# A change to a kernel

A Trainium2 kernel in Tile. Each change is traced through the code before it is run; then its result is given, and at the end why.

## The inputs

From the reference program:

~~~python
D_MODEL = 1024
BATCH = 1
SEQ = 1024
DEPTH = 1
D_SSM = 512
SSM_GROUP = 16
N_SSM_GROUPS = D_SSM // SSM_GROUP
SSM_STATE = 64
D_ATTN = D_MODEL - D_SSM
HEAD_DIM = 64
N_Q_HEADS = D_ATTN // HEAD_DIM
N_KV_HEADS = 2
Q_PER_KV = N_Q_HEADS // N_KV_HEADS
KV_DIM = N_KV_HEADS * HEAD_DIM
D_IN = D_SSM + D_ATTN + 2 * KV_DIM
WINDOW = 128
BLOCK = 128
N_BUCKETS = 32
MAX_DISTANCE = 128
D_FF = 2816
CONV_WIDTH = 3
N_MOD = 6
EPS = 1e-6
NEG_INF = -1e30
GRID_W = 64
CTX_LEN = 256
HG_DK = 128
HG_WIDTH = D_MODEL // 2
HG_HEADS = HG_WIDTH // HG_DK
HG_CHUNK = 64
SC_WIDTH = D_MODEL // 4
SC_TAPS = 3
SG_WIDTH = D_MODEL // 4
SG_HEADS = 4
SG_HEAD_DIM = SG_WIDTH // SG_HEADS
SG_CHUNK = 128
MIX_WIDTH = HG_WIDTH + SC_WIDTH + SG_WIDTH
HG_STATE_COLS = 3 * HG_WIDTH
IN_COLS = 5 * HG_WIDTH + 3 * SC_WIDTH + 2 * SG_WIDTH
ALPHA = (2 * DEPTH) ** 0.25
BETA = (8 * DEPTH) ** -0.25
TINY = 1e-30
O_Q = 3 * HG_WIDTH
O_G = 4 * HG_WIDTH
O_SC = 5 * HG_WIDTH
O_SG = O_SC + 3 * SC_WIDTH
def setup_inputs(seed=0):
    out = dict(first_inputs(seed))
    for name, value in second_inputs(seed + 1).items():
        if name != "x":
            out[name + "_2"] = value
    return out
def setup_inputs(seed=0):
    import zlib
    import numpy as np
    out = dict(_drawn_inputs(seed))
    spreads = {}
    factors = {'norm1_w': 3.841,
     'lam_re': 64.0,
     'lam_im': 29.76,
     'log_dt': 35.008,
     'ssm_b_re': 41.672,
     'ssm_b_im': 42.84,
     'ssm_c_re': 43.432,
     'ssm_c_im': 40.272,
     'b_glu': 8.0,
     'q_norm_w': 8.0,
     'k_norm_w': 8.0,
     'sinks': 173.711,
     'out_norm_ssm': 4.94,
     'out_norm_attn': 5.012,
     'norm2_w': 3.887,
     'conv_b': 8.0,
     'ctx_2': 85.911,
     'c_ctx_2': 5.48,
     'hg_norm_g_2': 2.819,
     'sg_ln_g_2': 2.716}
    for name, (base, spread) in spreads.items():
        noise = np.random.default_rng([zlib.crc32(name.encode()), seed]).standard_normal(out[name].shape)
        drawn = base * np.exp(spread * noise) if base else spread * noise
        out[name] = jnp.asarray(drawn.astype(out[name].dtype))
    for name, factor in factors.items():
        out[name] = (out[name] * factor).astype(out[name].dtype)
    return out
~~~

## The kernel

This version passes the check below. Parts that the changes do not touch are left out, as marked.

~~~python
import math
from contextlib import ExitStack
from itertools import cycle
import numpy as np
import concourse.bass as bass
import concourse.tile as tile
from concourse import mybir
F32 = mybir.dt.float32
F32R = mybir.dt.float32r
I32 = mybir.dt.int32
U8 = mybir.dt.uint8
AF = mybir.ActivationFunctionType
ALU = mybir.AluOpType
AX = mybir.AxisListType
P = 128
D = 1024
L = 1024
KT = D // P
NT = L // P
DFF = 2816
NF = DFF // P
PLAIN = 3
EPS = 1e-6
ALPHA = 2.0 ** 0.25
LEVELS = (64, 32, 16, 8, 4, 2, 1)
NEG = -1e30
LN_TINY = math.log(1e-30)
# ... lines 28 to 32 left out
MAGIC = 12582912.0
PI_LO = 3.1415925
COLS = [
# ... lines 36 to 42 left out
COL_AT = {}
# ... lines 44 to 47 left out
NCOL = _o
ROWS = ["bm2", "bm5", "ab2", "ab5", "ln1_g", "ln1_b", "ln2_g", "ln2_b", "sg", "sinks"]
class Net:
    def __init__(self, tc, es, ins, out):
        self.tc, self.nc, self.es, self.a, self.out = tc, tc.nc, es, ins, out
        pool = lambda name, **kw: es.enter_context(tc.tile_pool(name=name, bufs=1, **kw))
        self.cst = pool("cst")
        self.sm = pool("sm")
        self.act = pool("act")
        self.dr = pool("dr", space=bass.MemoryType.DRAM)
        self.w = pool("w")
        self.rawp = pool("raw", side="right")
        self.turn = False
        self.psctx, self.psn = {}, {}
    def col(self, name, i=0, n=1):
        o, _ = COL_AT[name]
        return self.cols[:, o + i:o + i + n]
    def pool(self, es, name, side=None):
        kw = {} if side is None else {"side": side}
        return es.enter_context(self.tc.tile_pool(name=name, bufs=1, **kw))
    def psum(self, layer=0, **roles):
        for k in sorted(self.psctx, reverse=True):
            if k >= layer:
                self.psctx.pop(k).close()
        self.psctx[layer] = es = self.es.enter_context(ExitStack())
        for r, n in roles.items():
            self.psn[r] = cycle([es.enter_context(self.tc.tile_pool(name=f"ps_{r}{j}", bufs=1, space=bass.MemoryType.PSUM))
                                 for j in range(n)])
    def pt(self, role, *shape):
        if callable(role):
            return role(*shape)
        n = 1024 if role.isupper() else 512
        return next(self.psn[role]).tile(list(shape) or [P, n], F32, tag=role, name="ps_" + role, bufs=1)
    def small(self, role, n=1, bufs=3):
        return self.sm.tile([P, n], F32, tag=role, name=role, bufs=bufs)
    def rstd(self, ss, scale):
        nc = self.nc
        nc.vector.tensor_scalar(ss, ss, scale, EPS, op0=ALU.mult, op1=ALU.add)
        nc.gpsimd.tensor_tensor(ss, ss, self.mhalf[:, 0:ss.shape[1]], op=ALU.pow)
    def raw(self, src, third=None):
        if third is None:
            t = self.rawp.tile([P, 1024], F32, tag="wr", name="wr", bufs=2)
        else:
            t = third.tile([P, 1024], F32, tag="wr3", name="wr", bufs=1)
        self.nc.sync.dma_start(t, src)
        return t
    def piece(self, src, row=None, ext=None):
        nc = self.nc
        pool, n, x = (self.w, 4, "") if ext is None else (*ext, "x")
        raw = self.raw(src)
        hi = pool.tile([P, 1024], F32R, tag="wh" + x, name="wh", bufs=n)
        lo = pool.tile([P, 1024], F32R, tag="wl" + x, name="wl", bufs=n)
        if row is not None:
            nc.vector.tensor_tensor(row[0](raw), row[0](raw), row[1], op=ALU.mult)
        self.split(hi, lo, raw)
        return hi, lo
    def split(self, hi, lo, x):
        self.nc.scalar.copy(hi, x)
        self.turn = not self.turn
        (self.nc.gpsimd if self.turn else self.nc.vector).tensor_sub(lo, x, hi.bitcast(F32))
    def split_on(self, eng, hi, lo, x):
        self.nc.scalar.copy(hi, x)
        return eng.tensor_sub(lo, x, hi.bitcast(F32))
    def gate_row(self, i):
        t = self.rawp.tile([P, D], F32, tag="grow", name="grow", bufs=1)
        self.nc.sync.dma_start(t, self.gates[i].partition_broadcast(P))
        return t
    def mm3(self, out, terms):
        n = 3 * len(terms)
        i = 0
        for lh, ll, rh, rl in terms:
            for a, b in ((lh, rh), (lh, rl), (ll, rh)):
                self.nc.tensor.matmul(out, a, b, start=i == 0, stop=i == n - 1)
                i += 1
    def new_act(self):
        return tuple(self.act.tile([P, KT, 512], F32R, tag="a16", name="a16", bufs=4) for _ in range(2))
    def gemm_T(self, out, w, src, kts=KT):
        self.mm3(out, [(w[0][:, k * P:(k + 1) * P], w[1][:, k * P:(k + 1) * P], src[0][:, k], src[1][:, k])
                       for k in range(kts)])
    def gemm_tok(self, out, ws, n, src, j, order=None):
        kk = 1024 // n
        w = lambda k, i: ws[k // kk][i][:, (k % kk) * n:(k % kk) * n + n]
        sl = slice(j * P, (j + 1) * P)
        self.mm3(out, [(src[0][:, k, sl], src[1][:, k, sl], w(k, 0), w(k, 1))
                       for k in order or range(len(ws) * kk)])
    def setup(self):
        nc, a = self.nc, self.a
        self.cols = self.cst.tile([P, NCOL], F32, name="cols")
        nc.sync.dma_start(self.cols, a["cols"])
        self.ident = self.cst.tile([P, P], F32, name="ident")
        nc.sync.dma_start(self.ident, a["ident"])
        self.ones = self.cst.tile([P, P], F32, name="ones")
        nc.vector.memset(self.ones, 1.0)
        self.mhalf = self.cst.tile([P, 32], F32, name="mhalf")
        nc.vector.memset(self.mhalf, -0.5)
        self.half = self.cst.tile([P, 1], F32, name="half")
        nc.vector.memset(self.half, 0.5)
        self.cact = self.cst.tile([P, 24], F32, name="cact")
# ... lines 146 to 149 left out
        self.gates = self.dr.tile([4, D], F32, name="gates")
        self.mods = {}
    def mod_col(self, name, half, acc, bias, role, plus_one=False, gain=None):
# ... lines 153 to 158 left out
        if name not in self.mods:
            self.mods[name] = self.cst.tile([P, KT], F32, name=f"mod_{name}")
        t = self.mods[name][:, 4 * half:4 * half + 4]
        nc.vector.tensor_add(t, ps, self.col(bias, 4 * half, 4))
        if plus_one:
            nc.vector.tensor_scalar(t, t, 1.0, None, op0=ALU.add)
        if gain is not None:
            nc.vector.tensor_mul(t, t, self.col(gain, 4 * half, 4))
    def mod_row(self, i, half, acc, bias, role):
        nc = self.nc
        r = ROWS.index(bias)
        sl = slice(half * 512, half * 512 + 512)
        b = self.sm.tile([1, 512], F32, tag="mrow", name="mrow", bufs=1)
        nc.sync.dma_start(b, self.a["rows"][r:r + 1, sl])
        ps = self.pt(role, 1, 512)
        nc.tensor.matmul(ps, self.ones[:, 0:1], acc, start=True, stop=True)
        nc.vector.tensor_add(b, b, ps)
        nc.sync.dma_start(self.gates[i:i + 1, sl], b)
    def mod_gate1(self, pool):
        nc = self.nc
        accs = [pool.tile([P, 512], F32, tag="pp", name="macc", bufs=2) for _ in range(2)]
        for k in range(KT):
            t = pool.tile([P, D], F32, tag="sb", name="mw", bufs=3)
            nc.sync.dma_start(t, self.a["w_mod"][k * P:(k + 1) * P, 2 * D:3 * D])
            s = self.cact[:, k:k + 1]
            for half, acc in enumerate(accs):
                th = t[:, half * 512:half * 512 + 512]
                if half:
                    nc.scalar.mul(th if k else acc, th, s)
                    if k:
                        nc.gpsimd.tensor_add(acc, acc, th)
                elif k == 0:
                    nc.vector.tensor_scalar(acc, th, s, None, op0=ALU.mult)
                else:
                    nc.vector.scalar_tensor_tensor(acc, th, s, acc, op0=ALU.mult, op1=ALU.add)
        return accs
    MODS_OUT = [("w_mod", 3, [0], "sh2", "bm3"), ("w_mod", 4, [0], "sc2", "bm4")]
    MODS_UP = [("w_mod", 5, 0, 1, "bm5"), ("ada_w", 0, 1, "sh_a", "ab0"), ("ada_w", 0, 2, "sh_a", "ab0"),
               ("ada_w", 1, 1, "sc_a", "ab1"), ("ada_w", 1, 2, "sc_a", "ab1")]
    MODS_DOWN = [("ada_w", 2, 1, 2, "ab2"), ("ada_w", 3, 1, "sh_b", "ab3"), ("ada_w", 4, 1, "sc_b", "ab4")]
    MODS_OUT2 = [("ada_w", 5, [1], 3, "ab5")]
    def mod_put(self, to, half, acc, bias, vec, role):
        if isinstance(to, int):
            self.mod_row(to, half, acc, bias, role)
        else:
            self.mod_col(to + ("c" if vec == 2 else ""), half, acc, bias, role, plus_one=to.startswith("sc"),
                         gain="norm2" if to == "sc2" else None)
    def mods_out(self, pool, plan, role):
        nc, v = self.nc, self.nc.vector
        for w, part, (vec,), to, bias in plan:
            accs = [pool.tile([P, 512], F32, tag="hT", name="macc", bufs=2) for _ in range(2)]
            for k in range(KT):
                t = pool.tile([P, D], F32, tag="xn", name="xn", bufs=4)
# ... lines 212 to 222 left out
    def mod_half(self, w, part, vec, half, acc, pool):
        nc, v = self.nc, self.nc.vector
        def load(k):
            t = pool.tile([P, 512], F32, tag="mw", name="mw", bufs=2)
            nc.sync.dma_start(t, self.a[w][k * P:(k + 1) * P, part * D + half * 512:part * D + half * 512 + 512])
            return t
        t = load(0)
        for k in range(KT):
            yield
# ... lines 232 to 236 left out
            if k < KT - 1:
                t = load(k + 1)
    def mods_up(self, role):
        for w, part, vec, to, bias in self.MODS_UP:
            for half in range(2):
                acc = self.mpool.tile([P, 512], F32, tag="macc", name="macc", bufs=1)
                yield from self.mod_half(w, part, vec, half, acc, self.mpool)
                self.mod_put(to, half, acc, bias, vec, role)
    def mods_down(self, accs, pool):
        self.sums = []
        for w, part, vec, to, bias in self.MODS_DOWN:
            for half in range(2):
                acc = accs[:, len(self.sums)]
                self.sums.append((to, half, acc, bias, vec))
                yield from self.mod_half(w, part, vec, half, acc, pool)
    def mods_end(self, ps):
        for j, (to, half, acc, bias, vec) in enumerate(self.sums):
            self.mod_put(to, half, acc, bias, vec,
                         lambda m, n: ps[0:m, 0:n] if n > 4 else ps[0:m, 4 * j:4 * j + 4])
    def moments(self, x, bn=None):
        nc = self.nc
        first = 0 if bn is None else 1
        if bn is None:
            bn = self.sm.tile([P, 2, 6], F32, tag="bn", name="bn", bufs=4)
        for h in range(first, 2):
            nc.vector.bn_stats(bn[:, h], x[:, h * 512:(h + 1) * 512])
        mv = self.small("mv", 2)
        nc.vector.bn_aggr(mv, bn)
        self.rstd(mv[:, 1:2], 1.0)
        return mv[:, 0:1], mv[:, 1:2]
# ... lines 267 to 281 left out
    def norm_affine(self, x, g, b, bn=None):
        m, r = self.moments(x, bn)
        self.nc.vector.scalar_tensor_tensor(x, x, m, g, op0=ALU.subtract, op1=ALU.mult)
        self.nc.vector.scalar_tensor_tensor(x, x, r, b, op0=ALU.mult, op1=ALU.add)
    def transpose_mod(self, tiles, act, scale, shift, htile, j0=0, role="tp"):
# ... lines 287 to 290 left out
        for i, k0 in enumerate(range(0, KT, kk)):
            if not groups:
                pair = self.pt(role[i % 2] if isinstance(role, tuple) else role), htile()
                groups = [[t[:, c:c + 512].rearrange("p (k n) -> p k n", k=kk) for t in pair]
# ... lines 295 to 309 left out
    def pipe(self, *stages):
        def done(i):
            for j in range(i, i + 1 if i < NT - 1 else NT + len(stages) - 1):
                for k, stage in enumerate(stages):
                    if 0 <= j - k < NT:
                        stage(j - k)
        return done
    def exp_acc(self, pool, out, x, n):
        v = self.nc.vector
        tl = lambda i: pool.tile([P, n], F32, tag=f"e{n}_{i}", name="e", bufs=1)
        y, nf, q, s = tl(0), tl(1), tl(2), tl(3)
        si = pool.tile([P, n], I32, tag=f"ei{n}", name="ei", bufs=1)
# ... lines 322 to 332 left out
    def sincos(self, pool, sn, cs, th, n):
        v = self.nc.vector
        tl = lambda i: pool.tile([P, n], F32, tag=f"sc{n}_{i}", name="sc", bufs=1)
# ... lines 336 to 346 left out
    def cmul(self, eng, outr, outi, ar, ai, br, bi, t0, t1, conj=False):
        eng.tensor_tensor(t0, ar, br, op=ALU.mult)
        eng.tensor_tensor(t1, ai, bi, op=ALU.mult)
        eng.tensor_tensor(outr, t0, t1, op=ALU.add if conj else ALU.subtract)
        eng.tensor_tensor(t0, ai, br, op=ALU.mult)
        eng.tensor_tensor(t1, ar, bi, op=ALU.mult)
        eng.tensor_tensor(outi, t0, t1, op=ALU.subtract if conj else ALU.add)
    def s5_small(self, pool):
        self.s5_buf = lambda r: pool.tile([P, 1152 if r == "C" else 1024], F32, tag="s5" + r, name="s5" + r, bufs=1)
        nc, v = self.nc, self.nc.vector
        s = self.s5 = {}
        tl = lambda n, w=16: s.setdefault(n, pool.tile([P, w], F32, name=f"s5_{n}"))
# ... lines 359 to 361 left out
        s["d"] = pool.tile([16, 32], F32, name="s5_d")
# ... lines 363 to 372 left out
        pw = s["pw"] = pool.tile([P, 2, 9, 16], F32, name="s5_pw")
# ... lines 374 to 377 left out
        t0 = pool.tile([P, 4, 16], F32, name="s5_t0")
        t1 = pool.tile([P, 4, 16], F32, name="s5_t1")
# ... lines 380 to 401 left out
    def s5_tables(self, pool, q):
# ... lines 403 to 406 left out
        raw = pool.tile([P, 4, 4, 16], F32, tag="s5raw", name="s5raw", bufs=1)
# ... lines 408 to 410 left out
        bb = pool.tile([P, 2, 4, 16], F32, tag="s5bb", name="s5bb", bufs=1)
        t0 = pool.tile([P, 4, 16], F32, tag="s5ta", name="s5ta", bufs=1)
        t1 = pool.tile([P, 4, 16], F32, tag="s5tb", name="s5tb", bufs=1)
        self.cmul(v, bb[:, 0], bb[:, 1], bre, bim, bc(s["fr"]), bc(s["fi"]), t0, t1)
        wc = pool.tile([P, 2, 4, 9, 16], F32, tag="s5wc", name="s5wc", bufs=1)
# ... lines 416 to 436 left out
        wint = pool.tile([P, 2, 4, P], F32, tag="s5win", name="s5win", bufs=1)
# ... lines 438 to 452 left out
        dd = pool.tile([16, 8, 16], F32, tag="s5dd", name="s5dd", bufs=1)
# ... lines 454 to 456 left out
        tt = pool.tile([P, 8, P], F32, tag="s5t", name="s5t", bufs=1)
# ... lines 458 to 461 left out
        e = pool.tile([P, 2, 4, P], F32, tag="s5e", name="s5e", bufs=1)
# ... lines 463 to 515 left out
    def block1_in(self):
# ... lines 517 to 524 left out
        xn = []
        def norm_half(h):
            for i in range(4 * h, 4 * h + 4):
                x = m0.tile([P, D], F32, tag="x", name="x", bufs=2)
                nc.sync.dma_start(x, a["x"][i * P:(i + 1) * P])
                t = m0.tile([P, D], F32, tag="xn", name="xn", bufs=8)
                self.norm_tile(x, t, "rms")
                xn.append(t)
        norm_half(0)
        self.s5_small(s5p)
        self.tables = self.s5_tables(s5p, 0)
        for half in range(2):
            ps = self.pt("g", 1, 512)
            acc = m0.tile([P, 512], F32, tag="macc", name="macc", bufs=2)
            w = [self.act.tile([P, KT, 512], F32, tag="a16", name="a16", bufs=4) for _ in range(2)]
# ... lines 540 to 549 left out
            row = m0.tile([1, 512], F32, tag="mrow0", name="mrow0", bufs=1)
# ... lines 551 to 554 left out
        htile = lambda: m0.tile([P, 512], F32, tag="hT", name="hT", bufs=3)
        norm_half(1)
        for h in range(2):
            self.aT.append(self.new_act())
            self.transpose_mod(xn[4 * h:4 * h + 4], self.aT[-1], self.mods["sc1"], self.mods["sh1"], htile)
        es.close()
        self.u_dr = self.dr.tile([4, P, 8, P], F32, name="u_dr")
        self.z_dr = self.dr.tile([4, P, 8, P], F32, name="z_dr")
# ... lines 563 to 572 left out
    def mixers(self):
        nc, v, a = self.nc, self.nc.vector, self.a
        mq = self.mq
        t2 = lambda r: mq.tile([P, 512], F32, tag="q" + r, name="q" + r, bufs=2)
# ... lines 577 to 583 left out
        def attend(s):
            if s < 2 * NT:
                self.attn_score(mq, s, qs, st)
            if 0 < s <= 2 * NT:
                self.attn_values(mq, t2, s - 1, st)
            if s > 2 and s % 2:
                self.attn_out(t2, (s - 3) // 2, st)
        ops = False
        for c in order:
# ... lines 593 to 609 left out
            if c == "Q":
                wq = wq or [self.piece(a["w_q"][k]) for k in range(4)]
                qs.append(self.q_tile(i, wq, old, t2))
            if c == "A":
                if not ops:
                    ops = True
                    self.psum(1, o=1)
                if i % 4 == 0 and len(self.aT) == i // 4:
                    self.aT.append(self.new_act())
                attend(2 * i)
                attend(2 * i + 1)
            if c == "G":
                while len(self.aT) < 2:
                    self.aT.append(self.new_act())
                self.glu(self.pool(gl, "m1g", "right"))
        attend(2 * NT)
# ... lines 626 to 628 left out
    def attn_setup(self, pool):
        self.kT = pool.tile([P, L], F32, name="kT")
        self.v = pool.tile([P, NT, P], F32, name="v")
        self.bias = pool.tile([P, 8, 256], F32, name="bias")
        self.sinks = pool.tile([P, 8], F32, name="sinks")
        r = ROWS.index("sinks")
        self.nc.sync.dma_start(self.sinks, self.a["rows"][r, 0:8].partition_broadcast(P))
        self.kw = pool.tile([P, 1], F32, name="kw")
        self.nc.vector.tensor_mul(self.kw, self.col("qn"), self.col("kn"))
        self.nc.vector.tensor_scalar(self.kw, self.kw, 0.125, None, op0=ALU.mult)
        self.attn_bias(pool)
# ... lines 640 to 654 left out
    def q_tile(self, i, w, act, t2):
# ... lines 656 to 670 left out
        q = self.mq.tile([P, 4, P], F32, tag="q", name="q", bufs=6)
        nc.scalar.copy(q, pt)
        return q
    def attn_bias(self, pool):
        nc, v, a = self.nc, self.nc.vector, self.a
        t2 = lambda t, n: pool.tile([P, 512], F32, tag=t, name="bs", bufs=n)
        wide = pool.tile([P, D], F32, tag="sb", name="bs", bufs=3)
        oh, rb = wide[0:32, 0:384], self.sm.tile([32, 8], F32, tag="rb", name="rb", bufs=1)
# ... lines 679 to 687 left out
        vec = self.dr.tile([8, 384], F32, name="bias_dr")
# ... lines 689 to 698 left out
    def attn_score(self, pool, s, qs, st):
# ... lines 700 to 708 left out
        st[s] = sb = pool.tile([P, 2, 2, 256], F32, tag="sb", name="sb", bufs=3)
# ... lines 710 to 730 left out
    def attn_values(self, pool, t2, s, st):
        nc, v = self.nc, self.nc.vector
        b, j2 = s // 2, s % 2
        nb = min(b + 1, 2)
        sb = st.pop(s)
        if j2 == 0:
            st["po"] = self.pt("o", P, 8, 64)
        po = st["po"]
        for j in range(2):
            pt = self.pt("tp", P, 2, 2, P)
            pts = pool.tile([P, 2, 2, P], F32, tag="pp", name="pp", bufs=2)
            for e in range(2):
                for kk in range(nb):
                    nc.tensor.transpose(pt[:, e, kk], sb[:, e, j, kk * P:(kk + 1) * P], self.ident)
            nc.scalar.copy(pts[:, :, 0:nb], pt[:, :, 0:nb])
            for e in range(2):
                for kk in range(nb):
                    nc.tensor.matmul(po[:, 4 * e + 2 * j2 + j], pts[:, e, kk],
                                     self.v[:, b - nb + 1 + kk, 64 * e:64 * e + 64],
                                     start=kk == 0, stop=kk == nb - 1)
        if j2:
            den = st.pop(("den", b))
            v.reciprocal(den, den)
            st["o", b] = o = t2("n")
            v.tensor_tensor(o.rearrange("p (h d) -> p h d", h=8), po,
                            den[:, :, None].to_broadcast([P, 8, 64]), op=ALU.mult)
    def attn_out(self, t2, b, st):
        nc, v = self.nc, self.nc.vector
        o, sq = st.pop(("o", b)), t2("s")
        ss = self.small("sso")
        nc.scalar.activation(sq, o, AF.Square, accum_out=ss)
        self.rstd(ss, 1.0 / 512)
        v.tensor_scalar(o, o, ss, None, op0=ALU.mult)
        pt = self.pt("tp", P, 4, P)
        for kt in range(4):
            nc.tensor.transpose(pt[:, kt], o[:, kt * P:(kt + 1) * P], self.ident)
        m = t2("s").rearrange("p (k t) -> p k t", k=4)
        v.tensor_tensor(m, pt, self.col("on_attn", 0, 4)[:, :, None].to_broadcast([P, 4, P]), op=ALU.mult)
        hi, lo = (t[:, 4:8, (b % 4) * P:(b % 4 + 1) * P] for t in self.aT[b // 4])
        nc.scalar.copy(hi, m)
        nc.gpsimd.tensor_sub(lo, m, hi.bitcast(F32))
    def glu(self, pool):
        nc, v, a = self.nc, self.nc.vector, self.a
        zp = [tuple(t[:, 0:4] for t in self.aT[n]) for n in range(2)]
        z = []
        for q in range(4):
            z.append(pool.tile([P, 1024], F32, tag="z", name="z", bufs=4))
            nc.sync.dma_start(z[q], self.z_dr[q].rearrange("p t c -> p (t c)"))
            for n in range(2):
                sl = slice(n * 512, n * 512 + 512)
                nc.scalar.copy(zp[n][0][:, q], z[q][:, sl])
                nc.gpsimd.tensor_sub(zp[n][1][:, q], z[q][:, sl], zp[n][0][:, q].bitcast(F32))
        hb = self.small("hb", 4)
        v.tensor_scalar(hb, self.col("b_glu", 0, 4), 0.5, None, op0=ALU.mult)
        w = [self.piece(a["w_glu"][i]) for i in range(2)]
        tot = pool.tile([P, 1024], F32, tag="tot", name="tot", bufs=1)
        for m in range(4):
            wm = [t.rearrange("p (m f) -> p m f", m=2)[:, m % 2] for t in w[m // 2]]
            for n in range(2):
                sl = slice(n * 512, n * 512 + 512)
                ps = self.pt("s5")
                self.gemm_T(ps, wm, zp[n], 4)
                sg = pool.tile([P, 512], F32, tag="sg", name="sg", bufs=2)
                nc.scalar.activation(sg, ps, AF.Tanh, bias=hb[:, m:m + 1], scale=0.5)
                v.scalar_tensor_tensor(z[m][:, sl], sg, 1.0, z[m][:, sl], op0=ALU.add, op1=ALU.mult)
                sq = tot[:, sl] if m == 0 else pool.tile([P, 512], F32, tag="sq", name="sq", bufs=2)
                nc.scalar.activation(sq, z[m][:, sl], AF.Square)
                if m:
                    nc.gpsimd.tensor_add(tot[:, sl], tot[:, sl], sq)
        ssp = self.pt("s5", P, NT)
        for t in range(NT):
            nc.tensor.matmul(ssp[:, t:t + 1], tot[:, t * P:(t + 1) * P], self.ones[:, 0:1], start=True, stop=True)
        ss = self.small("ss8", 8)
        v.tensor_copy(ss, ssp)
        self.rstd(ss, 0.25 / 512)
        v.tensor_scalar(ss, ss, 0.5, None, op0=ALU.mult)
        fs = []
        for n in range(2):
            dg = pool.tile([P, 4, P], F32, tag="sq", name="dg", bufs=2)
            v.tensor_tensor(dg, self.ident[:, None, :].to_broadcast([P, 4, P]),
                            ss[:, 4 * n:4 * n + 4, None].to_broadcast([P, 4, P]), op=ALU.mult)
            fs.append(self.pt("s5", P, 4, P))
            nc.tensor.matmul(fs[n], self.ones, dg, start=True, stop=True)
        for m in range(4):
            for n in range(2):
                zt = z[m].rearrange("p (t c) -> p t c", t=8)[:, 4 * n:4 * n + 4]
                v.scalar_tensor_tensor(zt, zt, self.col("on_ssm", m), fs[n], op0=ALU.mult, op1=ALU.mult)
            for n in range(2):
                zv = z[m].rearrange("p (t c) -> p c t", t=8)[:, 64 * n:64 * n + 64]
                hi, lo = (t[:, m].rearrange("p (c t) -> p c t", t=8) for t in self.aT[n])
                self.split(hi, lo, zv)
    def out_gemm(self, pool, name, gate, xs_in, done, order, alpha=None, step=iter(()), act_in=None):
        nc, v = self.nc, self.nc.vector
        g = self.gate_row(gate)
        def load(nh):
            gh = g[:, None, nh * 512:nh * 512 + 512].to_broadcast([P, 2, 512])
            ws = {}
            for q in dict.fromkeys(k // 2 for k in order):
                ws[q] = self.piece(self.a[name][4 * nh + q], (lambda t: t.rearrange("p (k n) -> p k n", k=2), gh),
                                   (pool, 4) if nh else None)
                if act_in and nh == 0:
                    act_in(2 * q)
                    act_in(2 * q + 1)
            return ws
        ws = [load(0)]
        for nh, i in [(0, 0), (0, 1), (0, 2), (0, 3), (1, 0), (1, 1), (1, 2), (1, 3), *((h, i) for i in range(4, NT) for h in (0, 1))]:
            xo = self.xs[i][:, nh * 512:nh * 512 + 512]
            if nh == 0 and xs_in(i) is not None:
                nc.sync.dma_start(self.xs[i], xs_in(i))
            ps = self.pt("g")
            self.gemm_tok(ps, ws[nh], 512, self.aT[i // 4], i % 4, order)
            if alpha is None:
                v.tensor_add(xo, xo, ps)
            else:
                v.scalar_tensor_tensor(xo, xo, alpha, ps, op0=ALU.mult, op1=ALU.add)
            if nh:
                done(i)
            elif i < 4:
                for _ in range(4):
                    next(step, None)
                if i == 1:
                    ws.append(load(1))
    def block1_out(self):
        nc, a = self.nc, self.a
        self.psum(1, m=1)
        self.m2 = self.es.enter_context(ExitStack())
        self.mpool = self.pool(self.m2, "mods", "right")
        es = ExitStack()
        xs_pool = self.pool(es, "xs", "right")
        self.xs = [xs_pool.tile([P, D], F32, name=f"xs{i}") for i in range(NT)]
        self.x1_dr = self.dr.tile([NT, P, D], F32, name="x1_dr")
        pool = self.pool(es, "ln2")
        turn2 = cycle([(pool, "hT"), (self.mpool, "mw")])
        def htile():
            p, tag = next(turn2)
            return p.tile([P, 512], F32, tag=tag, name=tag, bufs=2)
        new, xn = [], []
        def norm(i):
            nc.sync.dma_start(self.x1_dr[i], self.xs[i])
            xn.append(pool.tile([P, D], F32, tag="xn", name="xn", bufs=4))
            self.norm_tile(self.xs[i], xn[i], "rms")
        def turn(i):
            if i % 4 == 0:
                new.append(self.new_act())
            if i % 2:
                self.transpose_mod(xn[i - 1:i + 1], new[-1], self.mods["sc2"], self.mods["sh2"], htile, i % 4 - 1, ("s5", "tp"))
        self.out_gemm(pool, "w_out", 0, lambda i: a["x"][i * P:(i + 1) * P], self.pipe(norm, turn),
                      (4, 5, 6, 7, 0, 1, 2, 3), step=self.mods_out(pool, self.MODS_OUT, "m"))
        self.aT = new
        es.close()
    def ffn(self, up, down, gate, act_fn, x_dr, setup, done, slots, step=iter(()), alpha=None, mods=False, end_up=lambda: None):
        g_dr = [self.dr.tile([P, L], F32, name=f"g{p}_{up}") for p in range(NF)]
        self.up_proj(up, act_fn, g_dr, step, mods)
        end_up()
        self.down_proj(down, gate, g_dr, x_dr, setup, done, slots, alpha, mods)
    def mm_half(self, out, w, o, bh, bl, start=True, stop=True):
        i = 0
        for k in range(4):
            wh, wl = (t[:, o + k * P:o + (k + 1) * P] for t in w)
            for a, b in ((wh, bh[:, k]), (wh, bl[:, k]), (wl, bh[:, k])):
                self.nc.tensor.matmul(out, a, b, start=start and i == 0, stop=stop and i == 11, skip_group_check=True)
                i += 1
    def behind(self, ins, step):
        with self.tc.issue_after(ins.ins):
            next(step, None)
    def up_proj(self, up, act_fn, g_dr, step, mods):
        nc, v, g = self.nc, self.nc.vector, self.nc.gpsimd
        es = ExitStack()
        tt = self.pool(es, "tt")
        first = self.pool(es, "up0", "right")
        pool = self.pool(es, "up", "right")
        T2, T3, T4 = (tuple(tt.tile([P, 4, 512], F32R, name=f"T{j}{x}") for x in "hl") for j in (2, 3, 4))
        B = [tuple(t[:, 4 * r:4 * r + 4] for t in self.aT[n]) for r in range(2) for n in range(2)]
        B11, B12, B21, B22 = B
        T1, T1f = B12, []
        spare = lambda: (self.mpool if mods else pool).tile([P, 512], F32, tag="macc", name="t1", bufs=1)
        stile = lambda: first.tile([P, 4, 512], F32, tag="S", name="S", bufs=1)
        turn = cycle((None, None, first))
        gtile = lambda: pool.tile([P, L], F32, tag="gt", name="gt", bufs=2)
        def plain(p, order):
            ws = [self.piece(self.a[up][p, part]) for part in range(2)]
            u, gt = self.pt("U"), gtile()
            gs = [self.pt(r) for r in "yv"]
            for n in order:
                self.gemm_T(u[:, n * 512:n * 512 + 512], ws[0], self.aT[n])
                self.gemm_T(gs[n], ws[1], self.aT[n])
                nc.scalar.copy(gt[:, n * 512:n * 512 + 512], gs[n])
            return u, gt
        def sums():
            T1f.extend(pool.tile([P, 512], F32, tag=n, name="t1", bufs=b) for n, b in (("u2", 2), ("u2", 2), ("u4", 1)))
            T1f.append(spare())
            for k in (slice(0, 2), slice(2, 4)):
                f = lambda t, x: t[x][:, k].bitcast(F32)
                t3, t2 = (pool.tile([P, L], F32, tag=n, name="t" + n, bufs=b).rearrange("p (k t) -> p k t", k=2)
                          for n, b in (("cv1", 1), ("cv0", 2)))
                g.tensor_sub(t3, f(B22, 0), f(B12, 0))
                g.tensor_add(t3, t3, f(B22, 1))
                g.tensor_sub(t3, t3, f(B12, 1))
                self.split_on(g, T3[0][:, k], T3[1][:, k], t3)
                for j in range(k.start, k.stop):
                    h, l = ([t[x][:, j].bitcast(F32) for x in range(2)] for t in (B12, B11))
                    v.tensor_sub(T1f[j], h[0], l[0])
                    v.tensor_add(T1f[j], T1f[j], h[1])
                    v.tensor_sub(T1f[j], T1f[j], l[1])
                for b, t in ((B22, T2), (B21, T4)):
                    if b is B22:
                        for j in range(2):
                            v.tensor_sub(t2[:, j], b[0][:, k.start + j].bitcast(F32), T1f[k.start + j])
                    else:
                        v.tensor_sub(t2, f(b, 0), t2)
                    v.tensor_add(t2, t2, f(b, 1))
                    self.split_on(v, t[0][:, k], t[1][:, k], t2)
        def put_t1():
            for k in range(4):
                self.split_on(v, T1[0][:, k], T1[1][:, k], T1f[k])
        def prep(p):
            rv, rg = (self.raw(self.a[up][p, part], next(turn)) for part in range(2))
            A11, A12, A21, A22 = rv[:, 0:512], rv[:, 512:1024], rg[:, 0:512], rg[:, 512:1024]
            S = stile()
            def slot(*xs):
                w = [self.w.tile([P, 1024], F32R, tag=t, name=t, bufs=4) for t in ("wh", "wl")]
                o = 0
                for x in xs:
                    n = x.shape[-1]
                    self.split_on(g, w[0][:, o:o + n], w[1][:, o:o + n], x)
                    o += n
                return w
# ... lines 958 to 966 left out
        def seven(p):
            a, b, c, d = prep(p)
            U, y, z, gt = self.pt("U"), self.pt("y"), self.pt("v"), gtile()
            X, Z = U[:, 0:512], U[:, 512:1024]
            u2 = pool.tile([P, 512], F32, tag="u2", name="u2", bufs=2)
            u4 = pool.tile([P, 512], F32, tag="u4", name="u4", bufs=1)
            self.mm_half(X, a, 0, *B11, stop=False)
            nc.scalar.copy(u2, X)
            self.mm_half(y, a, 512, *T2)
            self.behind(v.tensor_add(u2, u2, y), step)
            self.mm_half(z, b, 0, *T3, stop=False)
            self.behind(v.tensor_add(u4, u2, z), step)
            self.mm_half(Z, b, 512, *T1, stop=False)
            self.behind(v.tensor_add(gt[:, 512:1024], u4, Z), step)
            self.mm_half(X, c, 0, *B21, start=False)
            self.mm_half(z, c, 512, *T4, start=False)
            self.behind(v.tensor_add(gt[:, 0:512], u2, z), step)
            self.mm_half(Z, d, 0, *B22, start=False)
            ins = v.tensor_add(Z, u2, Z)
            if p % 4 == 0:
                self.behind(ins, step)
            return U, gt
        def act(p, us):
            nc.scalar.dma_start(g_dr[p], act_fn(pool, p, us))
# ... lines 991 to 1000 left out
        act(NF - 1, last)
        for _ in step:
            pass
        es.close()
    def down_proj(self, down, gate, g_dr, x_dr, setup, done, slots, alpha, mods):
# ... lines 1006 to 1011 left out
        with self.tc.high_priority(offset=200):
            g = self.gate_row(gate)
        raw = lambda: rpool.tile([P, 1024], F32, tag="rx", name="rx", bufs=3)
        NQ = NF // 2
        step = iter(())
        def load(nh, q):
            gh = g[:, None, nh * 512:nh * 512 + 512].to_broadcast([P, 2, 512])
            r = self.raw(self.a[down][nh * NQ + q])
            w = [self.w.tile([P, 1024], F32R, tag=t, name=t, bufs=4) for t in ("wh", "wl")]
            r2 = r.rearrange("p (k n) -> p k n", k=2)
            self.behind(v.tensor_tensor(r2, r2, gh, op=ALU.mult), step)
            self.split_on(nc.gpsimd, *w, r)
            hs = []
            for p in (2 * q, 2 * q + 1):
                r = raw()
                nc.sync.dma_start(r, g_dr[p])
                h, l = (inner.tile([P, L], F32R, tag=t, name=t, bufs=6) for t in ("gh", "gl"))
                self.behind(self.split_on(v, h, l, r), step)
                hs.append((h, l))
            return w, hs
        def product(ps, i, q, w, hs):
            sl = slice(i * P, (i + 1) * P)
            j = 0
            for x, (h, l) in enumerate(hs):
                wh, wl = (t[:, x * 512:x * 512 + 512] for t in w)
                for a, b in ((h, wh), (h, wl), (l, wh)):
                    nc.tensor.matmul(ps, a[:, sl], b, start=q == 0 and j == 0, stop=q == NQ - 1 and j == 5,
                                     skip_group_check=True)
                    j += 1
        def put(ps, i, nh):
            xo = self.xs[i][:, nh * 512:nh * 512 + 512]
            if alpha is not None:
                v.scalar_tensor_tensor(xo, xo, alpha, ps, op0=ALU.mult, op1=ALU.add)
            else:
                v.tensor_add(xo, xo, ps)
        self.bnx = bn = pool.tile([P, NT, 2, 6], F32, tag="bnx", name="bnx", bufs=1)
        for nh in range(2):
            ps = [self.pt("d") for _ in range(NT)]
            if nh == 0:
                with self.tc.high_priority(offset=200):
                    two = [load(0, q) for q in range(2)]
                for tiles in (slots[:6], slots[6:]):
                    for q in range(2):
                        for i in tiles:
                            product(ps[i], i, q, *two[q])
                lo = self.act.tile([P, KT, 512], F32R, tag="a16", name="a16", bufs=4).bitcast(F32)
                lo = lo.rearrange("p (i k) t -> p i (k t)", i=4)
                hi = pool.tile([P, 4, D], F32, tag="xs", name="xs", bufs=1)
                self.xs = [lo[:, i] for i in range(4)] + [hi[:, i] for i in range(4)]
                if mods:
                    accs = self.act.tile([P, KT, 512], F32R, tag="a16", name="a16", bufs=4).bitcast(F32)
                    step = self.mods_down(accs, pool)
            late = NQ - 3 if nh else NQ
            for q in range(0 if nh else 2, late):
                w, hs = load(nh, q)
                if nh == 0 and q < 6:
                    for i in ((q - 2) * 2, (q - 2) * 2 + 1):
                        nc.sync.dma_start(self.xs[i], x_dr[i])
                for i in slots:
                    product(ps[i], i, q, w, hs)
                    if q == NQ - 1:
                        put(ps[i], i, 0)
                        v.bn_stats(bn[:, i, 0], self.xs[i][:, 0:512])
            if nh:
                for _ in step:
                    pass
                setup(pool, raw, ps)
                three = [load(1, q) for q in range(late, NQ)]
                for i in range(NT):
                    for q in range(late, NQ):
                        product(ps[i], i, q, *three[q - late])
                    put(ps[i], i, 1)
                    if mods and i == 3:
                        self.mods_end(ps[3])
                    done(i)
        es.close()
    def gate1(self, pool, p, us):
        nc, v = self.nc, self.nc.vector
        ts = []
        for part in range(2):
            m = part * NF + p
            wt = lambda j: self.col("conv_w", j * 44 + m)
            t = pool.tile([P, L], F32, tag=f"cv{part}", name="cv", bufs=2 - part)
            nc.scalar.activation(t, us[part], AF.Identity, bias=self.col("conv_b", m), scale=wt(2))
            for j, s in ((1, 1), (0, 2)):
                v.scalar_tensor_tensor(t[:, s:], us[part][:, :L - s], wt(j), t[:, s:], op0=ALU.mult, op1=ALU.add)
            ts.append(t)
        nc.scalar.activation(ts[1], ts[1], AF.Silu)
        v.tensor_mul(ts[0], ts[0], ts[1])
        return ts[0]
    def gate2(self, pool, p, us):
        nc, v = self.nc, self.nc.vector
        wt = lambda j: self.col("fconv_w", j * NF + p)
        t = pool.tile([P, L], F32, tag="cv0", name="cv", bufs=2)
# ... lines 1106 to 1118 left out
    def block1_ffn(self):
        nc = self.nc
        self.x_dr = self.dr.tile([NT, P, D], F32, name="x_dr")
        new, xn, tiles = [], [], {}
        def setup(pool, raw, ps):
            free, tags = cycle(ps[0:3]), cycle(("hT", "mw"))
            own = lambda: pool.tile([P, 1024], F32, tag="xn", name="xn", bufs=1)
            four = cycle((raw, raw, raw, own))
            tiles.update(raw=lambda: next(four)(), ps=lambda: next(free),
                         h=lambda: pool.tile([P, 512], F32, tag=next(tags), name="hT", bufs=2))
        def norm(i):
            nc.sync.dma_start(self.x_dr[i], self.xs[i])
            xn.append(tiles["raw"]())
            self.norm_tile(self.xs[i], xn[i], "ln", act=True, bn=self.bnx[:, i])
        def turn(i):
            if i % 4 == 0:
                new.append(self.new_act())
            if i % 2:
                self.transpose_mod(xn[i - 1:i + 1], new[-1], self.mods["sc_a"], self.mods["sh_a"], tiles["h"],
                                   i % 4 - 1, tiles["ps"])
# ... lines 1139 to 1142 left out
    def block2_in(self):
# ... lines 1144 to 1149 left out
        self.mix_dr = self.dr.tile([KT, P, L], F32, name="mix_dr")
        self.v_dr = self.dr.tile([NT, P, 512], F32, name="v_dr")
        es = ExitStack()
        t3 = self.pool(es, "m3a")
        self.ctxT = tuple(pool.tile([P, KT, 256], F32R, name="ctxT" + s) for s in "hl")
        xn = []
        for i in range(2):
            x = t3.tile([P, D], F32, tag="cx", name="cx", bufs=2)
            nc.sync.dma_start(x, a["ctx"][i * P:(i + 1) * P])
            self.norm_tile(x, x, "ln")
            xn.append(x)
        self.transpose_mod(xn, self.ctxT, self.mods["sc_ac"], self.mods["sh_ac"],
                           lambda: t3.tile([P, 512], F32, tag="hT", name="hT", bufs=2))
        self.vc = pool.tile([P, 2, 512], F32, name="vc")
        wi = [self.piece(a["w2_i"][k]) for k in range(4)]
        for i in range(NT + 2):
# ... lines 1166 to 1171 left out
            if i % 2 == 0:
                t = self.rawp.tile([P, 2, 512], F32, tag="grow", name="vo", bufs=1)
# ... lines 1174 to 1181 left out
    def spatial_gate(self, pool):
        nc, v, a = self.nc, self.nc.vector, self.a
        r = ROWS.index("sg")
        lng = pool.tile([P, 512], F32, tag="lng", name="lng", bufs=1)
        nc.sync.dma_start(lng, a["rows"][r, 0:512].partition_broadcast(P))
        ws = pool.tile([P, 4, P], F32, tag="sgw", name="sgw", bufs=1)
        nc.sync.dma_start(ws, a["sg_w"])
        w = [self.piece(a["w2_sg"][k]) for k in range(4)]
        for half in range(2):
            us = pool.tile([P, 4, 256], F32, tag="us", name="us", bufs=1)
            vs = pool.tile([P, 4, 256], F32, tag="vs", name="vs", bufs=1)
            for j in range(4):
# ... lines 1194 to 1196 left out
                bn = self.sm.tile([P, 4, 6], F32, tag="bn4", name="bn4", bufs=2)
                mv = self.sm.tile([P, 4, 2], F32, tag="mv4", name="mv4", bufs=2)
# ... lines 1199 to 1210 left out
            mo = pool.tile([P, 4, 256], F32, tag="mo", name="mo", bufs=1)
            for g in range(4):
                cs = slice(64 * g, 64 * g + 64)
                ps = self.pt("lv", P, 4, 64)
                nc.tensor.matmul(ps, ws[:, g], vs[:, :, cs], start=True, stop=True)
                v.scalar_tensor_tensor(mo[:, :, cs], ps, self.col("sg_b", g), us[:, :, cs], op0=ALU.add, op1=ALU.mult)
            for kt in range(2):
# ... lines 1218 to 1220 left out
                t = pool.tile([P, 512], F32, tag="sgo", name="sgo", bufs=2)
                nc.scalar.copy(t, ps.rearrange("p j t -> p (j t)"))
                self.mix_out(6 + kt, t, slice(half, half + 1))
    def gemm_Z(self, src):
        w = self.piece(src)
        ps = self.pt("Z")
        for n in range(2):
            self.gemm_T(ps[:, n * 512:n * 512 + 512], w, self.aT[n])
        return w, ps
# ... lines 1230 to 1232 left out
        _, ps = self.gemm_Z(a["w2_sc"][m, 1])
        pr = full("lf")
        nc.scalar.copy(pr, ps)
        _, ps = self.gemm_Z(a["w2_sc"][m, 2])
# ... lines 1237 to 1241 left out
        _, ps = self.gemm_Z(a["w2_sc"][m, 0])
# ... lines 1243 to 1246 left out
    def log_gate(self, z, t, lk):
        nc, v = self.nc, self.nc.vector
        nc.scalar.copy(lk, z)
        v.scalar_tensor_tensor(t, lk, -1.0, lk, op0=ALU.mult, op1=ALU.max)
        nc.scalar.activation(t, t, AF.Tanh, scale=0.5)
        nc.scalar.activation(t, t, AF.Ln, bias=self.half, scale=0.5)
        v.scalar_tensor_tensor(t, lk, 0.0, t, op0=ALU.min, op1=ALU.add)
        v.tensor_sub(lk, t, lk)
        nc.gpsimd.tensor_scalar(t, t, LN_TINY, None, op0=ALU.max)
    def hgrn(self, pool, ctx):
        nc, v, g, a = self.nc, self.nc.vector, self.nc.gpsimd, self.a
        lev = pool.tile([P, len(LEVELS), P], U8, name="lev")
        keep = pool.tile([P, L], U8, name="keep")
        v.memset(keep, 1.0)
        v.memset(keep.rearrange("p (c t) -> p c t", t=P)[:, :, 0:1], 0.0)
        full = lambda n, b=1: pool.tile([P, L], F32, tag=n, name=n, bufs=b)
        half = lambda n, b=1: pool.tile([P, 512], F32, tag=n, name=n, bufs=b)
# ... lines 1264 to 1267 left out
        for h in range(4):
# ... lines 1269 to 1309 left out
            S = [pool.tile([P, 8, P], F32, tag=f"S{r}", name="S", bufs=1) for r in range(2)]
            nc.scalar.copy(S[0][:, 0], st[:, 0])
            nc.scalar.copy(S[1][:, 7], st[:, 1])
            if h == 3:
# ... lines 1314 to 1316 left out
                self.xs = [xs_pool.tile([P, D], F32, name=f"xs{i}") for i in range(5)]
                for i in range(5):
                    nc.sync.dma_start(self.xs[i], self.x_dr[i])
            _, zq = self.gemm_Z(a["w2_h"][h, 2])
            q = full("q")
# ... lines 1322 to 1326 left out
            vh = pool.tile([P, 8, P], F32, tag="vh", name="vh", bufs=1)
            nc.sync.dma_start(vh, self.v_dr[:, :, hs].rearrange("c s v -> s c v"))
            dec = self.sm.tile([P, 2, 8], F32, tag="dec", name="dec", bufs=2)
# ... lines 1330 to 1368 left out
    def gla_scores(self, pool, lev, gla, n):
        nc, v, g = self.nc, self.nc.vector, self.nc.gpsimd
        half = lambda t: pool.tile([P, 512], F32, tag=t, name=t, bufs=2)
# ... lines 1372 to 1399 left out
    def gla_out(self, pool, h, n, gla, pt, tot, vh, S, og):
        nc, v, g = self.nc, self.nc.vector, self.nc.gpsimd
        half = lambda t, k=1: pool.tile([P, 512], F32, tag=t, name=t, bufs=k)
# ... lines 1403 to 1423 left out
        tp = self.pt("tp", P, 4, P)
# ... lines 1425 to 1430 left out
    def mix_out(self, k, t, ns=slice(0, 2)):
        if k in self.mix_late:
            for i, n in enumerate(range(2)[ns]):
                self.split(self.aT[n][0][:, k], self.aT[n][1][:, k], t[:, 512 * i:512 * i + 512])
        else:
            self.nc.sync.dma_start(self.mix_dr[k, :, ns.start * 512:ns.stop * 512], t)
    def row(self, pool, n):
        t = pool.tile([P, D], F32, name=n)
        self.nc.sync.dma_start(t, self.a["rows"][ROWS.index(n)].partition_broadcast(P))
        return t
    def block2_out(self):
        nc, v, a = self.nc, self.nc.vector, self.a
        self.psum(tp=4, g=4)
        es = ExitStack()
        xs_pool = self.pool(es, "xs")
        self.xs += [xs_pool.tile([P, D], F32, name=f"xs{i}") for i in range(5, NT)]
        self.x2_dr = self.dr.tile([NT, P, D], F32, name="x2_dr")
        pool = self.pool(es, "ln4")
        htile = lambda: pool.tile([P, 512], F32, tag="hT", name="hT", bufs=2)
        def mix_in(k):
            if k not in self.mix_late:
                t = self.raw(self.mix_dr[k])
                for n in range(2):
                    self.split(self.aT[n][0][:, k], self.aT[n][1][:, k], t[:, n * 512:n * 512 + 512])
        new, xn, ln = [], [], []
        def norm(i):
            if i == 0:
                ln.extend(self.row(pool, n) for n in ("ln1_g", "ln1_b"))
            self.norm_affine(self.xs[i], *ln)
            nc.sync.dma_start(self.x2_dr[i], self.xs[i])
        def norm2(i):
            xn.append(pool.tile([P, D], F32, tag="xn", name="xn", bufs=4))
            self.norm_tile(self.xs[i], xn[i], "ln", act=True)
        def turn(i):
            if i % 4 == 0:
                new.append(self.new_act())
            if i % 2:
                self.transpose_mod(xn[i - 1:i + 1], new[-1], self.mods["sc_b"], self.mods["sh_b"], htile, i % 4 - 1)
# ... lines 1469 to 1473 left out
    def block2_ffn(self):
        nc = self.nc
        ln = []
        def setup(pool, raw, ps):
            ln.extend(self.row(pool, n) for n in ("ln2_g", "ln2_b"))
        def put(i):
            self.norm_affine(self.xs[i], *ln, bn=self.bnx[:, i])
            nc.sync.dma_start(self.out[0, i * P:(i + 1) * P], self.xs[i])
        self.psum(U=3, y=1, v=1)
        self.ffn("f_up", "f_down", 3, self.gate2, self.x2_dr, setup, put, (2, 3, 4, 5, 6, 7, 0, 1), alpha=ALPHA)
    def run(self):
        self.setup()
        self.block1_in()
        self.mixers()
        self.block1_out()
        self.block1_ffn()
        self.block2_in()
        self.block2_out()
        self.block2_ffn()
def _stat(w):
    k, m = w.shape
    return w.reshape(k // P, P, m // P, P).transpose(2, 1, 0, 3).reshape(m // P, P, k)
def _mov(w, n, kk):
    k, m = w.shape
    t = w.reshape(k // (P * kk), kk, P, m // n, n).transpose(3, 0, 2, 1, 4)
    return t.reshape(-1, P, kk * n)
def _bucket(n):
    n = np.maximum(n, 0)
    log_part = np.log(np.maximum(n, 1) / 16) / math.log(128 / 16)
    large = np.minimum(16 + (log_part * 16).astype(np.int32), 31)
    return np.where(n < 16, n, large).astype(np.int32)
def _arrays(i):
# ... lines 1506 to 1509 left out
    parts = {
# ... lines 1511 to 1515 left out
        "qn": np.tile(i["q_norm_w"][0], 2)[:, None], "kn": np.tile(i["k_norm_w"][0], 2)[:, None],
# ... lines 1517 to 1521 left out
    }
    rows = np.zeros((len(ROWS), D), np.float32)
    rows[0], rows[1], rows[2], rows[3] = b_mod[2], b_mod[5], ada_b[2], ada_b[5]
    for j, n in enumerate(("ln1_g_2", "ln1_b_2", "ln2_g_2", "ln2_b_2")):
        rows[4 + j] = i[n][0]
    rows[8, 0:256], rows[8, 256:512] = i["sg_ln_g_2"][0], i["sg_ln_b_2"][0]
    rows[9, 0:8] = i["sinks"][0]
    pg = lambda t: t.reshape(16, 2, 64, *t.shape[2:]).swapaxes(0, 1).swapaxes(1, 2).reshape(P, 16, *t.shape[2:])
    gp = lambda t: pg(np.reshape(t, (32, 64) + t.shape[3:]))
# ... lines 1531 to 1545 left out
    return {
        "cols": np.concatenate([parts[n] for n, _ in COLS], axis=1), "rows": rows,
        "ident": np.eye(P, dtype=np.float32), "flip": np.eye(P, dtype=np.float32)[::-1],
        "onehot": onehot, "band": band, "levels": np.stack(lev, axis=1).astype(np.float32).reshape(P, -1),
# ... lines 1550 to 1565 left out
def _body(tc, ins, out):
    with ExitStack() as es:
        Net(tc, es, ins, out).run()
_OUTS = [((1, L, D), "float32")]
def kernel(**inputs):
# ... lines 1571 to 1574 left out
    for name, a in _arrays({k: np.asarray(v) for k, v in inputs.items()}).items():
        a = np.ascontiguousarray(a)
        arrays[f"in_{name}"] = a
        args[name] = nc.dram_tensor(f"in_{name}", a.shape, mybir.dt.from_np(a.dtype), kind="ExternalInput").ap()
    shape, dtype = _OUTS[0]
    out = nc.dram_tensor("out_0", shape, mybir.dt.from_np(np.dtype(dtype)), kind="ExternalOutput").ap()
# ... lines 1581 to 1585 left out
~~~

## The check

Each version is built for the chip and then run in the instruction-level simulator with its race detector on. The run must end, and the outputs must be finite and agree with the reference within bounds. A version can fail by a data race, a semaphore race, a deadlock, NaN or inf, wrong values, a read of memory that it has not written, or a refusal by the build. The simulator fills memory that was never written with NaN and refuses most reads of bytes that still belong to an earlier tile. Tile gives a tile its slot at its first write; tiles of one tag take their slots in the order in which the code first writes them, while other ready work may be reordered; a deadlock over slots is found when the kernel is built.

## Change 1, to the kernel above

~~~diff
--- before.py
+++ after.py
@@ -832,24 +832,30 @@
                     act_in(2 * q)
                     act_in(2 * q + 1)
             return ws
+        def rows(i):
+            if xs_in(i) is not None:
+                nc.sync.dma_start(self.xs[i], xs_in(i))
         ws = [load(0)]
+        for i in range(2):
+            rows(i)
+        ws.append(load(1))
         for nh, i in [(0, 0), (0, 1), (0, 2), (0, 3), (1, 0), (1, 1), (1, 2), (1, 3), *((h, i) for i in range(4, NT) for h in (0, 1))]:
             xo = self.xs[i][:, nh * 512:nh * 512 + 512]
-            if nh == 0 and xs_in(i) is not None:
-                nc.sync.dma_start(self.xs[i], xs_in(i))
+            if nh == 0 and i > 1:
+                rows(i)
             ps = self.pt("g")
             self.gemm_tok(ps, ws[nh], 512, self.aT[i // 4], i % 4, order)
             if alpha is None:
                 v.tensor_add(xo, xo, ps)
             else:
                 v.scalar_tensor_tensor(xo, xo, alpha, ps, op0=ALU.mult, op1=ALU.add)
+            if alpha is None and nh == 0 and i < 4:
+                for _ in range(4):
+                    next(step, None)
+            if alpha is not None and i >= 4:
+                next(step, None)
             if nh:
                 done(i)
-            elif i < 4:
-                for _ in range(4):
-                    next(step, None)
-                if i == 1:
-                    ws.append(load(1))
     def block1_out(self):
         nc, a = self.nc, self.a
         self.psum(1, m=1)
~~~

### Trace

1. Diff, in order.
- A helper `rows(i)` now issues `nc.sync.dma_start(self.xs[i], xs_in(i))`.
- After `load(0)`, rows 0 and 1 are fetched, then `ws.append(load(1))` runs. It touches tags `wr` (2), `whx`/`wlx` (4 each) and `grow`.
- In the loop only rows with `i > 1` are fetched, at `nh == 0`.
- For `alpha is None`, four steps run at each of (0,0) to (0,3). For other alpha, one step runs at each trip with `i >= 4`, before `done(i)`. The generator touches tags `hT` and `xn`, and a PSUM tile at its end.
- The old step block and the old `load(1)` at `i == 1` go.

2. Does every read of `ws[1]` and `xs[i]` still have a writer? `ws` is [load(0), load(1)] before trip (0,0), and `ws[1]` is first used at (1,0). `rows(0)` and `rows(1)` come before the loop, and `rows(2)` to `rows(7)` at (0,i). Each i is fetched once, before `xo` is added to. When `xs_in(i)` is None nothing is issued, as before. The data has its writers.

3. Does the earlier `load(1)` run out of slots? `load(0)` takes four `wh` and four `wl` from `self.w`. `load(1)` passes `(pool, 4)`, so its four pairs go to `whx`/`wlx`, with exactly four slots each and no other user in this function. `wr` has two slots, and each raw is released once multiplied by `gh` and split; none of that waits for a gemm of this function. `g` holds the one `grow` slot through both loads. In the `act_in` case, `mix_in` raws all come inside `load(0)`. Nothing circular arises, and no tile is added, so space is unchanged.

4. Block 1: `out_gemm(..., step=self.mods_out(pool, self.MODS_OUT, "m"))` has alpha None. Trips (0,0), (0,1), (0,2), (0,3) give 4 x 4 = 16 steps, the old number, all before `done(0)` at (1,0). `mods["sc2"]` is therefore made before `turn(1)` reads it, as earlier. The accumulators in `hT` are finished before any `htile`. Block 1 holds.

5. Block 2: the call is in the left-out part of `block2_out`. `MODS_OUT2 = [("ada_w", 5, [1], 3, "ab5")]` has a single entry, and `mods_out` takes `hT` and `xn` tiles, the tags of pool `ln4`; that this plan is the step here is an inference. The printed `norm`, `norm2`, `turn` point to a three-stage pipe, and `alpha` is presumably ALPHA.

6. Are eight steps enough? Trips (0,4), (1,4), (0,5), (1,5), (0,6), (1,6), (0,7), (1,7) give eight. In block 1 sixteen steps must finish two entries, since nothing drains that generator and `sc2` is needed. One entry with the same body therefore needs at most eight. Row 3 of `gates` gets its writer before block 2's `down_proj` reads it; the count closes.

7. What do the steps share with the pipe now? `mods_out` opens with `accs = [pool.tile([P, 512], F32, tag="hT", name="macc", bufs=2) for _ in range(2)]`: both `hT` slots, from the first step at (0,4) to the final `mod_put` at the eighth, (1,7). Previously all steps came before `done(0)`. Block 2's `htile` is also `tag="hT" ... bufs=2` in the same pool.
With three stages, `done(3)` runs `turn(1)`, whose `hT` tiles come before the accumulators. `done(4)` runs `turn(2)`, with no transpose. `done(5)`, after step 4, runs `turn(3)`: `transpose_mod(xn[2:4], ...)`. Its `hT` tiles are written next in the tag's order, so they wait for an accumulator's release.

8. Can steps 5 to 8 proceed meanwhile? They need `xn` slots, of which there are four. At `done(5)`, xn[2], xn[3], xn[4] are held. The fourth slot serves steps 5 and 6, then `norm2(5)` takes it at `done(6)`. Step 7 needs xn[2] or xn[3] released, which needs the PE transposes of `turn(3)`. Those write PSUM: two token tiles at 256 columns give two k per 512-column tile, so KT = 8 needs four `tp` tiles (the exact grouping is partly left out). `self.psum(tp=4, g=4)` has four, freed by `turn(1)`. The transposes can finish without `hT`, xn[2] and xn[3] come free, and steps 7 and 8 find their inputs. This possible cycle is open by exactly that margin.

9. What does the end of the plan need? `to` is 3, so `mod_row` runs: `ps = self.pt(role, 1, 512)` and a matmul reading `acc`. Block 2 has only roles `tp` and `g`; the role string is left out.
If it is `tp`, the cycle of four pools has gone round once for `turn(3)`, so half 0 gets the pool of its first group. That PSUM tile is held until it is evacuated into an `hT` tile. The `hT` tile waits for `acc`, and `acc` waits for this matmul. The ring is closed: `tp` bank, `hT` slot, accumulator, `tp` bank. No reordering opens it.
If it is `g`, those banks are freed by `scalar_tensor_tensor` on the gemm results, and the accumulators are released in time.

10. Is the old activation store part of the trouble? `a16` has four slots. `new[0]` takes those of aT[0] after row 3's gemms, and `new[1]` is first written in `turn(5)`, within `done(7)`, after the last gemm is issued. The later steps do not read `aT`. This does not add a cycle.

11. Races and values: `b` and `gates[3:4]` are tracked tiles, and each `xs` row's DMA precedes its accumulate through Tile's dependence. The moved DMAs need no queue order. The Trainium skill's PSUM page asks for `first_mm` at a group's start; the `mod_row` matmul has `start=True` in its own bank. The moved operations introduce no unsuitable operand.

12. Weighing: the moved weight load and block 1 appear sound. The serious change is that block 2's accumulators hold both `hT` slots across `turn(3)`. The printed lines prove the overlap if the inferred plan is used; the closing edge depends on the unseen PSUM role. `tp` is the more plausible role, since it was idle at the old step location while `g` served gemms. The forecast is a slot deadlock when the kernel is built, with a pass possible if the role is `g`.

Verdict before the run: it deadlocks (chance of passing: 35 in 100).

### Result

The version deadlocked.

~~~text
DeadlockException: Deadlock detected!
Tile mrow_14579 (needed by I-14580, InstDMACopy from kernel.py::172) is waiting for a slot of tag 'mrow' (without tag= or offset=, a tile's tag is its name) of pool 'sm' (bufs=1); all of that tag's slots are held by mrow_14573.
Tile hT_14389 (needed by I-14392, InstActivation from kernel.py::301) is waiting for a slot of tag 'hT' (without tag= or offset=, a tile's tag is its name) of pool 'ln4' (bufs=2); all of that tag's slots are held by macc_14249, macc_14250.
Tile wr_15462 (needed by I-15463, InstDMACopy from kernel.py::92) is waiting for a slot of tag 'wr3' of pool 'up0' (bufs=1); all of that tag's slots are held by wr_15322.
Tile xn_14539 (needed by I-14540, InstDMACopy from kernel.py::212) is waiting for a slot of tag 'xn' (without tag= or offset=, a tile's tag is its name) of pool 'ln4' (bufs=4); all of that tag's slots are held by xn_14172, xn_14295, xn_14377, xn_14499.
Tile ps_tp_14606 (needed by I-14608, InstMatmult from kernel.py::300) is waiting for a slot of tag 'tp' of pool 'ps_tp2' (bufs=1); all of that tag's slots are held by ps_tp_14408.
Tile ps_tp_14616 (needed by I-14618, InstMatmult from kernel.py::300) is waiting for a slot of tag 'tp' of pool 'ps_tp3' (bufs=1); all of that tag's slots are held by ps_tp_14418.
Tile wr_15184 (needed by I-15185, InstDMACopy from kernel.py::92) is waiting for a slot of tag 'wr' (without tag= or offset=, a tile's tag is its name) of pool 'raw' (bufs=2); all of that tag's slots are held by wr_15049, wr_15055.
Tile wh_15051 (needed by I-15053, InstTensorCopy from kernel.py::105) is waiting for a slot of tag 'wh' (without tag= or offset=, a tile's tag is its name) of pool 'w' (bufs=4); all of that tag's slots are held by wh_14762, wh_14768, wh_14876, wh_14882.
If the tiles on a line above must be live at the same time, raise bufs= for their tag or give some of them another tag.
  line 1587, in kernel: with tile.TileContext(nc, schedule_with_timeline_sim=True) as tc:
~~~

## Trying a fix

Steps 7 and 9 found this: macc_14249 and macc_14250 hold both hT slots that hT_14389 of turn(3) needs. ps_tp_14606 drawing ps_tp2, after ps_tp_14408, fits two mod_row draws from tp. xn_14539, the seventh load, is stuck too. All eight generator steps must precede done(5).

~~~diff
--- before.py
+++ after.py
@@ -853,6 +853,7 @@
                 for _ in range(4):
                     next(step, None)
-            if alpha is not None and i >= 4:
-                next(step, None)
+            if alpha is not None and 4 <= i < 6:
+                for _ in range(2):
+                    next(step, None)
             if nh:
                 done(i)
~~~

Two steps at each of (0,4), (1,4), (0,5) and (1,5) still make eight, so both accumulators and both tp tiles are finished before turn(3) asks for hT. Only xn[2] and xn[3] are held meanwhile, which leaves two xn slots for the loads. The early load(1) stays. The remaining risk is a fault behind the deadlock, such as a race around the moved weight load; the message shows no sign of one. Chance of passing: 90 in 100.

The patched version passed the check.

The run confirms that eight steps before `done(5)` cure the deadlock; it was not a run on a chip. The patch keeps the early `load(1)` and issues no step at rows 6 and 7. "the seventh load" and the `tp` draws are counts through left-out lines. The code shows no second place to mend.

## Why change 1 failed

A tile keeps its slot until its last accessor is done, so a plan whose accumulators hold every slot of a tag cannot span a stage that writes that tag and also holds what the plan still needs. The message and the shared `hT` tag show this. In the kernel before the change, `out_gemm` ran all steps before `done(0)`, ahead of every transpose.

What the tries leave open is why `xn[2]` and `xn[3]` stay held. The ids between the `tp` tiles of `turn(3)` likely leave room for two k per tile, each with its own evacuation into `hT`. Tile puts accesses of two engines to one bank in order, so the second k's transposes likely wait for the first evacuation, and with it for `hT`.

On a chip. The build stops while the instructions are being ordered, so no program exists and nothing reaches a chip.

The trace in hindsight. Step 7 decided it: both `hT` slots are held across `turn(3)`. Step 8 fails at "The transposes can finish without `hT`, xn[2] and xn[3] come free": the message shows an `xn` load still waiting with all four slots held, by the count of ids likely `xn[2]` to `xn[5]`. Step 9's branch for `g`, "the accumulators are released in time", and step 12's "the closing edge depends on the unseen PSUM role" likely fall with it, since the accumulators still need that load whichever role `mod_row` uses. The counts of 16 and 8 steps, the four `xn` slots and `turn(3)` in `done(5)` hold. Steps 5 and 9 rested on left-out lines; the ids fit eight steps and make the `tp` role likely. The patched version keeps the early `load(1)` and passes, which supports step 3.

To carry over. When a generator's steps are moved among pipeline stages, check which tags its long-lived tiles share with those stages, and whether every slot of a shared tag stays held across a stage that needs one.
